# A change to a kernel

A Trainium2 kernel in Tile for eight cores. Each change is traced through the code before it is run; then its result is given, and at the end why.

## The inputs

From the reference program:

~~~python
D_MODEL = 1024
BATCH = 1
SEQ = 2048
DEPTH = 1
DEC_BATCH = 1
DEC_SEQ = 512
PAST_LEN = 128
N_MIXERS = 4
D_FF = 4 * D_MODEL
EPS = 1e-6
POOL_WINDOWS = (2, 4, 8, 16)
N_POOL_GROUPS = len(POOL_WINDOWS)
POOL_GROUP = D_MODEL // N_POOL_GROUPS
CONV_WIDTH = 31
SGU_WIDTH = D_MODEL
SGU_HEADS = 4
SGU_HEAD_DIM = SGU_WIDTH // SGU_HEADS
SGU_CHUNK = 128
FNET_GROUPS = 4
FNET_GROUP = D_MODEL // FNET_GROUPS
N_POOL_LAYERS = (DEPTH - 0 + N_MIXERS - 1) // N_MIXERS
N_CONV_LAYERS = (DEPTH - 1 + N_MIXERS - 1) // N_MIXERS
N_SGU_LAYERS = (DEPTH - 2 + N_MIXERS - 1) // N_MIXERS
N_FNET_LAYERS = (DEPTH - 3 + N_MIXERS - 1) // N_MIXERS
kernel_name = "interleaved_pool_conv_sgu_fourier_encoder"
_drawn_inputs = setup_float32
def setup_float32(seed: int = 0) -> dict:
    key = jax.random.key(0)
    ks = jax.random.split(key, 32)
    D = D_MODEL
    def nrm(k, shape, scale):
        return jax.random.normal(k, shape, jnp.float32) * scale
    def gain(k, shape):
        return 1.0 + 0.05 * jax.random.normal(k, shape, jnp.float32)
    return {
        "x_prompt": nrm(ks[0], (BATCH, SEQ, D), 1.0),
        "x_sample": nrm(ks[1], (DEC_BATCH, DEC_SEQ, D), 1.0),
        "norm_mix_g": gain(ks[2], (DEPTH, D)),
        "norm_mlp_g": gain(ks[3], (DEPTH, D)),
        "w_up": nrm(ks[4], (DEPTH, D, D_FF), D ** -0.5),
        "w_down": nrm(ks[5], (DEPTH, D_FF, D), D_FF ** -0.5),
        "final_norm_g": gain(ks[6], (D,)),
        "pool_w": nrm(ks[7], (N_POOL_LAYERS, N_POOL_GROUPS, POOL_GROUP, POOL_GROUP), POOL_GROUP ** -0.5),
        "pool_scale": gain(ks[8], (N_POOL_LAYERS, D)),
        "conv_w_in": nrm(ks[9], (N_CONV_LAYERS, D, 2 * D), D ** -0.5),
        "conv_b_in": nrm(ks[10], (N_CONV_LAYERS, 2 * D), 0.02),
        "conv_dw": nrm(ks[11], (N_CONV_LAYERS, CONV_WIDTH, D), CONV_WIDTH ** -0.5),
        "conv_dw_b": nrm(ks[12], (N_CONV_LAYERS, D), 0.02),
        "conv_ln_g": gain(ks[13], (N_CONV_LAYERS, D)),
        "conv_ln_b": nrm(ks[14], (N_CONV_LAYERS, D), 0.02),
        "conv_w_out": nrm(ks[15], (N_CONV_LAYERS, D, D), D ** -0.5),
        "conv_b_out": nrm(ks[16], (N_CONV_LAYERS, D), 0.02),
        "sgu_w_in": nrm(ks[17], (N_SGU_LAYERS, D, 2 * SGU_WIDTH), D ** -0.5),
        "sgu_b_in": nrm(ks[18], (N_SGU_LAYERS, 2 * SGU_WIDTH), 0.02),
        "sgu_ln_g": gain(ks[19], (N_SGU_LAYERS, SGU_WIDTH)),
        "sgu_ln_b": nrm(ks[20], (N_SGU_LAYERS, SGU_WIDTH), 0.02),
        "sgu_ws": nrm(ks[21], (N_SGU_LAYERS, SGU_HEADS, SGU_CHUNK, SGU_CHUNK), SGU_CHUNK ** -0.5),
        "sgu_bs": gain(ks[22], (N_SGU_LAYERS, SGU_HEADS, SGU_CHUNK)),
        "sgu_w_out": nrm(ks[23], (N_SGU_LAYERS, SGU_WIDTH, D), SGU_WIDTH ** -0.5),
        "sgu_b_out": nrm(ks[24], (N_SGU_LAYERS, D), 0.02),
        "fnet_w_out": nrm(ks[25], (N_FNET_LAYERS, D, D), D ** -0.5),
        "fnet_b_out": nrm(ks[26], (N_FNET_LAYERS, D), 0.02),
    }
def setup_float32(seed=0):
    import zlib
    import numpy as np
    out = dict(_drawn_inputs(seed))
    spreads = {}
    factors = {}
    for name, (base, spread) in spreads.items():
        noise = np.random.default_rng([zlib.crc32(name.encode()), seed]).standard_normal(out[name].shape)
        drawn = base * np.exp(spread * noise) if base else spread * noise
        out[name] = __import__('jax').numpy.asarray(drawn.astype(out[name].dtype))
    for name, factor in factors.items():
        out[name] = (out[name] * factor).astype(out[name].dtype)
    return out
def setup_inputs():
    return {k: jnp.asarray(v).astype(jnp.bfloat16) for k, v in setup_float32(0).items()}
~~~

## The kernel

This version passes the check below.

~~~python
from contextlib import ExitStack
import ml_dtypes
import numpy as np
import concourse.bass as bass
from concourse import mybir
from concourse.libnrt import PhysicalAddress, get_dma_mask_from_physical, physical_to_logical_core_id
D = 1024
F = 4096
S_P = 2048
S_S = 512
NP_ = 256
NS_ = 64
NT = NP_ + NS_
WINS = (2, 4, 8, 16)
EPS = 1e-6
KT = D // 128
FT = F // 128
DS = D // 2 + 1
ROWS = (128, 128, 112)
REACH = (((0, 136, 0),), ((120, 256, 0),), ((0, 8, 0), (248, 320, 8)))
WID = (136, 136, 80)
PITCH = (144, 144, 80)
BOFF = (0, 4 * PITCH[0], 4 * (PITCH[0] + PITCH[1]))
NBAND = 4 * sum(PITCH)
TOEP = 144
NSTAT = 4 * TOEP
NEND = 4 * WID[2] + NS_
def input_shard_spec():
    return {}
def _rank0_of(arm):
    first = arm.logical - arm.logical % 8
    for k in range(128):
        if physical_to_logical_core_id(k, arm.node_id_4) == first:
            return PhysicalAddress.from_phys(k, node_id=arm.node_id_4)
    raise AssertionError(first)
def _inside(g, t, lo, hi, win):
    a, b = np.maximum(t - win // 2, lo), np.minimum(t + win // 2, hi)
    return (g >= a) & (g < b), b - a
def _table():
    r, t = np.arange(128)[:, None], np.arange(TOEP)[None] - 8
    stat = [_inside(r, t, -999, 999, win)[0] / win - (r == t) for win in WINS]
    ends = np.zeros((8, ROWS[2], NEND), np.float32)
    for pid in range(8):
        own = 256 * pid
        rows_s = min(max(64 * pid - 8, 0), S_S - 80) + np.arange(80)[:, None]
        rows_p = np.concatenate([max(own - 8, 0) + np.arange(16), min(own + 248, S_P - 16) + np.arange(16)])[:, None]
        cols_s = 64 * pid + np.arange(64)[None]
        cols_p = own + np.concatenate([np.arange(8), 248 + np.arange(8)])[None]
        mine = (rows_p >= own) & (rows_p < own + 256)
        for w, win in enumerate(WINS):
            o = w * WID[2]
            full, cnt = _inside(rows_s, cols_s, 0, S_S, win)
            ends[pid, :80, o + 16:o + 80] = full / cnt - (rows_s == cols_s)
            full, cnt = _inside(rows_p, cols_p, 0, S_P, win)
            ends[pid, 80:, o:o + 16] = full / cnt - mine * _inside(rows_p, cols_p, -9999, 9999, win)[0] / win
        ends[pid, :80, 4 * WID[2]:] = rows_s == cols_s
    return np.concatenate(stat, 1).astype(ml_dtypes.bfloat16), ends.astype(ml_dtypes.bfloat16)
def kernel(tc, ins, outs):
    nc = tc.nc
    bf, f32 = mybir.dt.bfloat16, mybir.dt.float32
    AF, OP = mybir.ActivationFunctionType, mybir.AluOpType
    ENG = mybir.EngineType
    ts = bass.ts
    stat_np, ends_np = _table()
    stat_t = nc.inline_tensor(stat_np, name="band_table")
    ends_t = nc.inline_tensor(ends_np, name="ends_table")
    x_p, x_s = ins["x_prompt"][0], ins["x_sample"][0]
    w_up = ins["w_up"][0].rearrange("(k p) f -> p k f", p=128)
    w_dn = ins["w_down"][0].rearrange("(k p) d -> p k d", p=128)
    pool_w = ins["pool_w"][0].rearrange("g (c p) e -> p (g c) e", p=128)
    out_p, out_s = outs[0][0], outs[1][0]
    with ExitStack() as st:
        E = st.enter_context
        c = E(tc.sbuf_pool(name="c", bufs=1))
        wup_pool = E(tc.sbuf_pool(name="wup", bufs=5))
        wk = E(tc.sbuf_pool(name="wk", bufs=3))
        ps = E(tc.psum_pool(name="ps", bufs=8))
        pro = tc.sbuf_pool(name="pro", bufs=1)
        pr = pro.__enter__()
        def bank():
            return ps.tile([128, 512], f32, name="mm")
        pw = pr.tile([128, 8, 256], bf, name="pw")
        gv = pr.tile([24, 128], bf, name="gv")
        scb = pr.tile([128, D], bf, name="scb")
        xt = [pr.tile([128, D], bf, name=f"xt{r}") for r in range(3)]
        stat = c.tile([128, NSTAT], bf, name="stat")
        ends = pr.tile([ROWS[2], NEND], bf, name="ends")
        ident = c.tile([128, 128], bf, name="ident")
        nc.gpsimd.memset(ident[:], 0.0)
        nc.gpsimd.affine_select(out=ident[:], in_=ident[:], compare_op=OP.not_equal, fill=1.0, base=0, pattern=[[-1, 128]], channel_multiplier=1)
        ident = ident[:]
        for i, n in enumerate(("norm_mix_g", "norm_mlp_g")):
            nc.gpsimd.dma_start(out=gv[8 * i:8 * i + 8], in_=ins[n][0].rearrange("(k p) -> k p", p=128))
        nc.gpsimd.dma_start(out=gv[16:24], in_=ins["final_norm_g"].rearrange("(k p) -> k p", p=128))
        for arm in tc.SwitchCoreId([ENG.SP]):
            rank = arm.logical % 8
            own, s0 = 256 * rank, min(max(64 * rank - 8, 0), S_S - 80)
            before, after = max(own - 8, 0), min(own + 248, S_P - 16)
            nc.sync.dma_start(out=xt[0][:], in_=x_p[own:own + 128, :])
            nc.sync.dma_start(out=xt[1][:], in_=x_p[own + 128:own + 256, :])
            nc.sync.dma_start(out=xt[2][0:80], in_=x_s[s0:s0 + 80, :])
            nc.sync.dma_start(out=xt[2][80:96], in_=x_p[before:before + 16, :])
            nc.sync.dma_start(out=xt[2][96:112], in_=x_p[after:after + 16, :])
            nc.sync.dma_start(out=scb[0:32, 0:512], in_=ins["pool_scale"][0:1, 0:512].to_broadcast([32, 512]))
            nc.sync.dma_start(out=stat[:], in_=stat_t[:, :])
            nc.sync.dma_start(out=ends[:], in_=ends_t[rank])
        nc.sync.dma_start(out=pw[:, 0:4], in_=pool_w[:, 0:4])
        nc.sync.dma_start(out=scb[:, 512:D], in_=ins["pool_scale"][0:1, 512:D].to_broadcast([128, 512]))
        nc.sync.dma_start(out=pw[:, 4:8], in_=pool_w[:, 4:8])
        wub = []
        wdn = c.tile([128, FT, D], bf, name="wdn")
        def load_up(b):
            t = wup_pool.tile([128, KT, 512], bf, name="wub")
            for h in range(2 if b < 3 else 1):
                ks = slice(4 * h, 4 * h + 4) if b < 3 else slice(0, KT)
                nc.sync.dma_start(out=t[:, ks], in_=w_up[:, ks, ts(b, 512)])
            wub.append(t)
        for b in range(FT // 4):
            load_up(b)
        for h in range(2):
            for b in range(4):
                nc.sync.dma_start(out=wdn[:, ts(b, 8), ts(h, 512)], in_=w_dn[:, ts(b, 8), ts(h, 512)])
        g3b = c.tile([128, D], bf, name="g3b")
        nc.sync.dma_start(out=g3b[:], in_=ins["final_norm_g"].rearrange("(o d) -> o d", o=1).to_broadcast([128, D]))
        warm = c.tile([128, 512], bf, name="warm")
        nc.vector.memset(warm[:], 1.0)
        ones = warm[:, 0:128]
        epst = c.tile([128, 1], f32, name="epst")
        nc.vector.memset(epst[:], EPS)
        ssq = pr.tile([128, 6], f32, name="ssq")
        nc.vector.memset(ssq[:], 1.0)
        rest = pr.tile([128, 3], f32, name="rest")
        rms = pr.tile([128, 4], f32, name="rms")
        nc.scalar.activation(out=rms[:, 3:4], in_=epst[:], func=AF.Sqrt)
        gcol = c.tile([128, 24], f32, name="gcol")
        pws = pr.tile([128, 8, 256], bf, name="pws")
        diag = c.tile([128, KT, 128], bf, name="diag")
        junk = pr.tile([128, D], bf, name="junk")
        junk2 = [pr.tile([128, 640], bf, name=f"junk2_{r}") for r in range(3)]
        s1 = pr.tile([128, 3], f32, name="s1")
        band = pr.tile([128, NBAND], bf, name="band")
        dT = pr.tile([128, KT, NT], bf, name="dT")
        sq2 = pr.tile([128, KT, NT], bf, name="sq2")
        pad = [c.tile([128, 128], bf, name=f"pad{i}") for i in range(4)]
        x2g = c.tile([128, KT, NT], bf, name="x2g")
        x2r = c.tile([128, KT, NT], bf, name="x2r")
        a2T = c.tile([128, FT, NT], bf, name="a2T")
        xtok = [c.tile([128, KT, 128], bf, name=f"xtok{i}") for i in range(2)]
        s2b = c.tile([128, NT], f32, name="s2b")
        rms2 = c.tile([128, NT], f32, name="rms2")
        def dve_square(r, part, a, b):
            nc.vector.scalar_tensor_tensor(out=junk2[r][0:ROWS[r], 0:b - a], in0=xt[r][0:ROWS[r], a:b], scalar=1.0,
                                           in1=xt[r][0:ROWS[r], a:b], op0=OP.mult, op1=OP.mult,
                                           accum_out=ssq[0:ROWS[r], part:part + 1])
        def act_square(r, part, a, b):
            nc.scalar.activation(out=junk[0:ROWS[r], a:b], in_=xt[r][0:ROWS[r], a:b], func=AF.Square,
                                 accum_out=ssq[0:ROWS[r], part:part + 1])
        def invert(r):
            nc.vector.reciprocal(s1[0:ROWS[r], r:r + 1], rms[0:ROWS[r], r:r + 1])
        def scale_band(r, w0, w1):
            n = ROWS[r]
            to = band[0:n, BOFF[r] + w0 * PITCH[r]:BOFF[r] + w1 * PITCH[r]]
            if r < 2:
                to = to.rearrange("p (w c) -> p w c", w=w1 - w0)[:, :, 0:WID[r]]
                fr = stat[:, w0 * TOEP:w1 * TOEP].rearrange("p (w c) -> p w c", w=w1 - w0)[:, :, 8 - 8 * r:8 - 8 * r + WID[r]]
            else:
                fr = ends[:, w0 * WID[2]:w1 * WID[2]]
            nc.vector.tensor_scalar(out=to, in0=fr, scalar1=s1[0:n, r:r + 1], scalar2=None, op0=OP.mult)
        with tc.manual_schedule(engines={ENG.PE, ENG.DVE, ENG.Activation, ENG.Pool}):
            wp = bank()
            def spin(n):
                for i in range(n):
                    nc.tensor.matmul(wp[:], lhsT=ones, rhs=warm[:], start=True, stop=True)
            for p in range(32, 128, 32):
                nc.gpsimd.tensor_copy(scb[p:p + 32, 0:512], scb[0:32, 0:512])
            def scale_pool(eng, a, n, half=None):
                cols = slice(0, 256) if half is None else ts(half, 128)
                eng.tensor_tensor(
                    out=pws[:, a:a + n, cols].rearrange("p (g c) e -> p g c e", c=2),
                    in0=pw[:, a:a + n, cols].rearrange("p (g c) e -> p g c e", c=2),
                    in1=scb[:, 128 * a:128 * (a + n)].rearrange("p (g c e) -> p g c e", g=n // 2, c=1)[:, :, :, cols].to_broadcast([128, n // 2, 2, 256 if half is None else 128]),
                    op=OP.mult)
            px, pd = {}, {}
            def place(e, homes=None, rs=(0, 1, 2)):
                if e not in px:
                    px[e] = [(0, NT, home[e] if e < 2 else bank(), 0)] if homes is None else [(0, 192, homes[0], 320), (192, NT, homes[1], 320)]
                for r in rs:
                    a, b = ((0, 128), (128, 256), (256, 320))[r]
                    for lo, hi, t, at in px[e]:
                        l, h = max(lo, a), min(hi, b)
                        if l >= h:
                            continue
                        rhs = ident[:, l - a:h - a] if r < 2 else ends[0:80, 4 * WID[2]:]
                        n = ROWS[r] if r < 2 else 80
                        nc.tensor.matmul(t[:, at + l - lo:at + h - lo], lhsT=xt[r][0:n, ts(e, 128)], rhs=rhs,
                                         start=(l == lo and e != 4), stop=False, skip_group_check=True)
            pd[5] = wp
            for k in range(2, 5):
                pd[k] = bank()
            home = [bank(), bank()]
            early = ((0, None), (1, None), (2, (pd[2], pd[3])), (3, (pd[4], pd[5])), (4, home))
            pd[0], pd[1] = bank(), bank()
            spin(6)
            for r in range(2):
                if r:
                    spin(1)
                for e, homes in early:
                    place(e, homes, (r,))
            def root(r):
                n = ROWS[r]
                nc.scalar.activation(out=rms[0:n, r:r + 1], in_=ssq[0:n, 2 * r:2 * r + 1], func=AF.Sqrt, scale=1.0 / D, bias=rest[0:n, r:r + 1])
            def share(r):
                n = ROWS[r]
                nc.vector.tensor_scalar(out=rest[0:n, r:r + 1], in0=ssq[0:n, 2 * r + 1:2 * r + 2], scalar1=1.0 / D, scalar2=EPS, op0=OP.mult, op1=OP.add)
            act_square(0, 0, 0, 512)
            dve_square(0, 1, 512, D)
            share(0)
            act_square(1, 2, 0, 448)
            dve_square(1, 3, 448, D)
            root(0)
            act_square(2, 4, 0, 608)
            dve_square(2, 5, 608, D)
            share(1)
            share(2)
            gps = pd[0][:, NT:NT + 24]
            nc.tensor.matmul(gps, lhsT=gv[:], rhs=ident[0:24, 0:24], start=True, stop=True, skip_group_check=True)
            for e, homes in early:
                place(e, homes, (2,))
            root(1)
            root(2)
            nc.scalar.activation(out=gcol[:], in_=gps, func=AF.Copy)
            invert(0)
            scale_band(0, 0, 4)
            invert(1)
            invert(2)
            scale_band(1, 0, 1)
            scale_band(2, 0, 4)
            scale_band(1, 1, 4)
            scale_pool(nc.vector, 0, 2, 0)
            scale_pool(nc.gpsimd, 0, 2, 1)
            for h in range(2):
                scale_pool(nc.gpsimd, 2, 2, h)
            for g in range(2, 4):
                scale_pool(nc.gpsimd, 2 * g, 2)
            def pooled(k, r):
                for i, (a, b, o) in enumerate(REACH[r]):
                    o += BOFF[r] + (k // 2) * PITCH[r]
                    nc.tensor.matmul(pd[k][:, a:b], lhsT=xt[r][0:ROWS[r], ts(k, 128)], rhs=band[0:ROWS[r], o:o + b - a],
                                     start=(r == 0 and k not in (2, 3, 4, 5)), stop=(r == 2 and i == 1), skip_group_check=True)
            def drain_pooled(k):
                if k % 2:
                    nc.scalar.activation(out=dT[:, k], in_=pd[k][:, 0:NT], func=AF.Copy, scale=gcol[:, k:k + 1])
                else:
                    nc.vector.tensor_scalar(out=dT[:, k], in0=pd[k][:, 0:NT], scalar1=gcol[:, k:k + 1], scalar2=None, op0=OP.mult)
            def fold(b, a):
                nc.vector.tensor_tensor(out=sq2[:, a], in0=sq2[:, a], in1=sq2[:, b], op=OP.add)
            def mix(e):
                g = e // 2
                for cc in range(2):
                    for lo, hi, t, at in px[e]:
                        nc.tensor.matmul(t[:, at:at + hi - lo], lhsT=pws[:, 2 * g + cc, ts(e % 2, 128)], rhs=dT[:, 2 * g + cc, lo:hi],
                                         start=False, stop=(cc == 1), skip_group_check=True)
            def settle(e):
                for lo, hi, t, at in px[e]:
                    nc.scalar.activation(out=x2r[:, e, lo:hi], in_=t[:, at:at + hi - lo], func=AF.Copy)
                nc.vector.tensor_scalar(out=x2g[:, e], in0=x2r[:, e], scalar1=gcol[:, 8 + e:9 + e], scalar2=None, op0=OP.mult)
                if e % 2 or e == 6:
                    nc.vector.tensor_tensor(out=sq2[:, e], in0=x2r[:, e], in1=x2r[:, e], op=OP.mult)
                else:
                    nc.gpsimd.tensor_tensor(out=sq2[:, e], in0=x2r[:, e], in1=x2r[:, e], op=OP.mult)
            for k in range(6):
                pooled(k, 0)
            for ks in ((0, 1), (2, 3, 4, 5)):
                for r in (1, 2):
                    for k in ks:
                        pooled(k, r)
                        if r == 2:
                            drain_pooled(k)
            zz = []
            def up_k(ft, k):
                b = wub[ft // 4]
                nc.tensor.matmul(zz[ft][:, 0:NT], lhsT=b[:, k, ts(ft % 4, 128)], rhs=x2g[:, k], start=(k == 0), stop=(k == KT - 1))
            def more_pooled(k):
                pd[k] = bank()
                for r in range(3):
                    pooled(k, r)
                drain_pooled(k)
            mix(0)
            mix(1)
            more_pooled(6)
            settle(0)
            settle(1)
            mix(2)
            settle(2)
            more_pooled(7)
            mix(3)
            settle(3)
            zz.append(bank())
            zz.append(bank())
            for k in range(KT):
                for ft in range(2):
                    up_k(ft, k)
                for e in {1: (4,), 2: (5,), 3: (6, 7)}.get(k, ()):
                    if e > 4:
                        place(e)
                    mix(e)
                    settle(e)
            for j in range(4, KT):
                nc.gpsimd.tensor_scalar(out=diag[:, j], in0=ident, scalar1=gcol[:, 16 + j:17 + j], scalar2=None, op0=OP.mult)
            for t in pad:
                nc.gpsimd.memset(t[:], 0.0)
            def up_evac(ft):
                t = wk.tile([128, NT], bf, name="relu")
                nc.vector.scalar_tensor_tensor(out=t[:], in0=zz[ft][:, 0:NT], scalar=0.0, in1=s2b[:], op0=OP.max, op1=OP.mult)
                nc.scalar.activation(out=a2T[:, ft], in_=t[:], func=AF.Square)
            def up(ft):
                zz.append(bank())
                for k in range(KT):
                    up_k(ft, k)
            fold(7, 6)
            fold(5, 4)
            fold(6, 4)
            fold(3, 2)
            fold(1, 0)
            fold(2, 0)
            fold(4, 0)
            up(2)
            up(3)
            q = bank()
            nc.tensor.matmul(q[:, 0:NT], lhsT=ones, rhs=sq2[:, 0], start=True, stop=True)
            nc.scalar.activation(out=rms2[:], in_=q[:, 0:NT], func=AF.Sqrt, scale=1.0 / D, bias=epst[:])
            nc.vector.reciprocal(s2b[:], rms2[:])
            for ft in range(4):
                up_evac(ft)
            blocks = [(ci, bd, bt) for ci in range(2) for bd in range(4) for bt in range(4)]
            for ft in range(4, FT):
                up(ft)
                up_evac(ft)
                for ci, bd, bt in blocks[32 * (ft - 4) // (FT - 4):32 * (ft - 3) // (FT - 4)]:
                    t0 = 128 * ci + 32 * bt
                    nc.vector.transpose(out=xtok[ci][32 * bt:32 * bt + 32, :, 32 * bd:32 * bd + 32],
                                        in_=x2r[32 * bd:32 * bd + 32, :, t0:t0 + 32])
            pro.__exit__(None, None, None)
            rvp = E(tc.sbuf_pool(name="rvp", bufs=1, reuse_waits="tile"))
            near = [rvp.tile([128, 3, D], bf, name=f"near{i}") for i in range(2)]
            far = [rvp.tile([128, 4, D], bf, name=f"far{i}") for i in range(2)]
            near.append(rvp.tile([128, 2, DS], f32, name="near2"))
            far.append(rvp.tile([128, 2, DS], f32, name="far2"))
            os_near = rvp.tile([128, 2, D], bf, name="os_near")
            os_far = rvp.tile([128, 2, D], bf, name="os_far")
            ysend = rvp.tile([64, DS], f32, name="ysend")
            ysend_y = ysend[:].bitcast(bf)
            nc.gpsimd.memset(near[2][:], 0.0)
            nc.gpsimd.memset(far[2][:], 0.0)
            shared = [t[:] for t in near + far]
            cc = E(tc.collective(replica_groups=[list(range(8))], shared_outs=shared, sems=7))
            GROUPS = (((1, 2, 3, 4, 5, 6, 7),), ((1, 2), (3, 4, 5), (6, 7)), ((1, 2), (3, 4, 5), (6, 7)))
            FIRST = (0, 1, 4)
            def slot(ci, r):
                if ci < 2:
                    return near[ci][:, r - 1] if r < 4 else far[ci][:, r - 4]
                if r < 4:
                    return near[2][64:128, 0] if r == 3 else near[2][64 * (r - 1):64 * r, 1]
                return far[2][64 * (r % 2):64 * (r % 2) + 64, (r - 4) // 2]
            def send(ci, src, a, b, first=False, last=False):
                for arm in tc.SwitchCoreId([ENG.Pool]):
                    rank = arm.logical % 8
                    if rank == 0:
                        if first:
                            cc.wait_entry_barrier(synchronizes=shared)
                        if last:
                            for g, ranks in enumerate(GROUPS[ci]):
                                cc.wait_inc(cc.sems[FIRST[ci] + g], (3 if ci == 2 else 1) * sum(16 if r < 4 else 8 for r in ranks),
                                            acquire=[near[0][:], far[0][:]] if ci == 0 else [slot(ci, r) for r in ranks])
                        continue
                    to = _rank0_of(arm)
                    dst = slot(ci, rank)[:, a:b]
                    sem = cc.sems[FIRST[ci] + [g for g, ranks in enumerate(GROUPS[ci]) if rank in ranks][0]]
                    cc.remote_dma(dst, src[:, a:b], remote_sem=sem, pid=to.pnc, routing_id=to.rid,
                                  dma_engine_mask=get_dma_mask_from_physical(arm.pa.phys, to.phys))
            def store(*pairs):
                for arm in tc.SwitchCoreId([ENG.SP]):
                    if arm.logical % 8 == 0:
                        for to, fr in pairs:
                            nc.sync.dma_start(out=to, in_=fr)
            def gather(ci, yo):
                send(ci, yo, 0, D, first=(ci == 0), last=True)
                dst = out_p.rearrange("(r c p) d -> c p r d", c=2, p=128)[ci]
                if ci == 0:
                    store((dst[:, 0], yo[:]), (dst[:, 1:4], near[0][:]), (dst[:, 4:8], far[0][:]))
                else:
                    store((dst[:, 0], yo[:]), (dst[:, 1:3], near[1][:, 0:2]), (dst[:, 3], near[1][:, 2]),
                          (dst[:, 4:6], far[1][:, 0:2]), (dst[:, 6:8], far[1][:, 2:4]))
            def down(j, c0, n, mid):
                m = bank()
                fuse = c0 == 256 and j == KT - 1
                if fuse:
                    nc.tensor.matmul(m[:, 0:n], lhsT=ident, rhs=x2r[:, j, c0:c0 + n], start=True, stop=False)
                for f in range(FT):
                    nc.tensor.matmul(m[:, 0:n], lhsT=wdn[:, f, ts(j, 128)], rhs=a2T[:, f, c0:c0 + n],
                                     start=(f == 0 and not fuse), stop=(f == FT - 1))
                    if f == 20 and mid:
                        mid()
                u = wk.tile([128, 128], bf, name="u") if n == 128 else pad[j % 2]
                sq = pad[2] if fuse else wk.tile([128, 128], bf, name="sq")
                if fuse:
                    nc.scalar.activation(out=sq[:, 0:n], in_=m[:, 0:n], func=AF.Square)
                    nc.scalar.activation(out=u[:, 0:n], in_=m[:, 0:n], func=AF.Copy)
                else:
                    nc.vector.tensor_tensor(out=u[:, 0:n], in0=m[:, 0:n], in1=x2r[:, j, c0:c0 + n], op=OP.add)
                    nc.scalar.activation(out=sq[:, 0:n], in_=u[:, 0:n], func=AF.Square)
                return u, sq
            def add_up(j, sq, acc):
                if j == 0:
                    nc.gpsimd.tensor_copy(acc[0][:, 0:64], sq[:, 0:64])
                elif j < KT - 1:
                    nc.gpsimd.tensor_tensor(out=acc[j == KT - 2][:, 0:64], in0=acc[0][:, 0:64], in1=sq[:, 0:64], op=OP.add)
            def to_rows(j, ug, bds):
                to = ysend_y[:, 0:D].rearrange("p (k d) -> p k d", d=128)
                for bd in bds:
                    for bt in range(2):
                        nc.vector.transpose(out=to[32 * bt:32 * bt + 32, j - 1:j + 1, 32 * bd:32 * bd + 32],
                                            in_=ug[32 * bd:32 * bd + 32, :, 32 * bt:32 * bt + 32])
            def post(j, u, sq, y, ss, acc):
                if j == KT - 1:
                    nc.tensor.matmul(ss[:, 0:1], lhsT=acc[1][:], rhs=ones[:, 0:1], start=True, stop=False)
                    nc.tensor.matmul(ss[:, 0:1], lhsT=sq[:], rhs=ones[:, 0:1], start=False, stop=True)
                nc.tensor.matmul(y[:, ts(j - 4, 128)], lhsT=u[:], rhs=diag[:, j], start=True, stop=True)
            def root3(n, ss):
                r3 = wk.tile([128, 1], f32, name="r3")
                nc.scalar.activation(out=r3[0:n], in_=ss[0:n, 0:1], func=AF.Sqrt, scale=1.0 / D, bias=epst[0:n])
                return r3
            z = c.tile([128, D], bf, name="z")
            zg = c.tile([128, D], bf, name="zg")
            def down_rows(ci):
                yo = c.tile([128, D], bf, name=f"yo{ci}")
                ss = wk.tile([128, 4], f32, name="ss")
                xr = xtok[ci][:].rearrange("p k d -> p (k d)")
                for h in range(2):
                    m = bank()
                    hs = ts(h, 512)
                    for f in range(FT):
                        nc.tensor.matmul(m[:], lhsT=a2T[:, f, ts(ci, 128)], rhs=wdn[:, f, hs], start=(f == 0), stop=(f == FT - 1))
                    nc.vector.tensor_tensor(out=z[:, hs], in0=m[:], in1=xr[:, hs], op=OP.add)
                    nc.scalar.activation(out=yo[:, hs], in_=z[:, hs], func=AF.Square, accum_out=ss[:, h:h + 1])
                    eng = nc.vector if h else nc.gpsimd
                    eng.tensor_tensor(out=zg[:, hs], in0=z[:, hs], in1=g3b[:, hs], op=OP.mult)
                    if h == 0:
                        nc.vector.tensor_scalar(out=ss[:, 2:3], in0=ss[:, 0:1], scalar1=1.0 / D, scalar2=EPS, op0=OP.mult, op1=OP.add)
                r3 = wk.tile([128, 1], f32, name="r3")
                nc.scalar.activation(out=r3[:], in_=ss[:, 1:2], func=AF.Sqrt, scale=1.0 / D, bias=ss[:, 2:3])
                def rest():
                    s3 = wk.tile([128, 1], f32, name="s3")
                    nc.vector.reciprocal(s3[:], r3[:])
                    nc.scalar.activation(out=yo[:, 0:512], in_=zg[:, 0:512], func=AF.Copy, scale=s3[:])
                    nc.vector.tensor_scalar(out=yo[:, 512:1024], in0=zg[:, 512:1024], scalar1=s3[:], scalar2=None, op0=OP.mult)
                    gather(ci, yo)
                return rest
            def scale_rows(eng, to, fr, h=None):
                s3 = fr[:, D // 2:DS]
                fr = fr.bitcast(bf)[:, 0:D] if h is None else fr.bitcast(bf)[:, ts(h, 512)]
                if eng is nc.scalar:
                    eng.activation(out=to, in_=fr, func=AF.Copy, scale=s3)
                else:
                    eng.tensor_scalar(out=to, in0=fr, scalar1=s3, scalar2=None, op0=OP.mult)
            def sample_post(j, y, ss):
                if j == 5:
                    nc.scalar.activation(out=ysend_y[:, 512:768], in_=y[0:64, 0:256], func=AF.Copy)
                elif j == 6:
                    nc.scalar.activation(out=ysend_y[:, 768:896], in_=y[0:64, 256:384], func=AF.Copy)
                    send(2, ysend, 256, 448)
                elif j == 7:
                    r3 = root3(64, ss)
                    nc.vector.tensor_copy(ysend_y[:, 896:D], y[0:64, 384:512])
                    nc.vector.reciprocal(ysend[:, D // 2:DS], r3[0:64])
                    send(2, ysend, 448, DS, last=True)
                    dst = out_s.rearrange("(s q) d -> q s d", q=128)
                    scale_rows(nc.vector, os_near[0:64, 0], ysend[:])
                    for h in range(2):
                        scale_rows(nc.vector, os_near[:, 1, ts(h, 512)], near[2][:, 1], h)
                    scale_rows(nc.scalar, os_near[64:128, 0], near[2][64:128, 0])
                    for h in range(2):
                        scale_rows(nc.vector, os_far[:, h], far[2][:, h])
                    store((out_s[0:64], os_near[0:64, 0]), (out_s[64:192, 0:512], os_near[:, 1, 0:512]),
                          (out_s[64:192, 512:D], os_near[:, 1, 512:D]), (dst[:, 2], os_far[:, 0]),
                          (out_s[192:256], os_near[64:128, 0]), (dst[:, 3], os_far[:, 1]))
            down_rows(0)()
            later = [down_rows(1)]
            pend = None
            y = bank()
            ss = bank()
            acc = (wk.tile([128, 128], f32, name="acc"), pad[3])
            ug = ready = None
            for j in range(KT):
                u, sq = down(j, 256, 64, pend)
                pend = None
                while later:
                    later.pop()()
                add_up(j, sq, acc)
                if ready:
                    to_rows(*ready)
                    ready = None
                    if j == 4:
                        send(2, ysend, 0, 256)
                if j < 4:
                    if j % 2 == 0:
                        ug = wk.tile([128, 2, 64], bf, name="ug")
                    nc.scalar.activation(out=ug[:, j % 2], in_=u[:, 0:64], func=AF.Copy, scale=gcol[:, 16 + j:17 + j])
                    if j % 2:
                        ready = (j, ug, range(4))
                    continue
                def pend(a=(j, u, sq, y, ss, acc)):
                    post(*a)
                    sample_post(a[0], y, ss)
            pend()
~~~

## The check

Each version is built for the chip and then run in the instruction-level simulator with its race detector on. The run must end, and the outputs must be finite and agree with the reference within bounds. A version can fail by a data race, a semaphore race, a deadlock, NaN or inf, wrong values, a read of memory that it has not written, or a refusal by the build. The simulator fills memory that was never written with NaN and refuses most reads of bytes that still belong to an earlier tile. Tile gives a tile its slot at its first write; tiles of one tag take their slots in the order in which the code first writes them, while other ready work may be reordered; a deadlock over slots is found when the kernel is built. The race detector takes semaphore waits and drains, with what follows from them, as order. Queue order serves between TensorE's matmuls and transposes, except in the row-tile case below; on another engine it does not order a compute instruction's write after an earlier compute instruction's read, whatever the distance. It also counts as data races, when nothing orders them, two engines on one PSUM bank and 32-partition quadrant, reads included; two matmuls from different row tiles of one tiling mode into one bank and quadrant; and two Pool instructions in which different Q7 cores both read or both write the same 16 partitions, the cores being counted from each operand's start partition. A wait on an engine's compute instruction covers its earlier compute instructions. Most reads of SBUF or PSUM bytes last written under another tensor's name are refused, padding included.

## Change 1, to the kernel above

~~~diff
--- before.py
+++ after.py
@@ -468,12 +468,11 @@
                     nc.scalar.activation(out=ysend_y[:, 512:768], in_=y[0:64, 0:256], func=AF.Copy)
                 elif j == 6:
                     nc.scalar.activation(out=ysend_y[:, 768:896], in_=y[0:64, 256:384], func=AF.Copy)
-                    send(2, ysend, 256, 448)
                 elif j == 7:
                     r3 = root3(64, ss)
                     nc.vector.tensor_copy(ysend_y[:, 896:D], y[0:64, 384:512])
                     nc.vector.reciprocal(ysend[:, D // 2:DS], r3[0:64])
-                    send(2, ysend, 448, DS, last=True)
+                    send(2, ysend, 256, DS, last=True)
                     dst = out_s.rearrange("(s q) d -> q s d", q=128)
                     scale_rows(nc.vector, os_near[0:64, 0], ysend[:])
                     for h in range(2):
~~~

### Trace

1. The diff has two hunks in `sample_post`.
   - The `j == 6` branch loses `send(2, ysend, 256, 448)`. This touches `ysend` f32 columns 256:448, the slots in `near[2]`/`far[2]`, and remote semaphores `cc.sems[4..6]`.
   - The `j == 7` branch changes `send(2, ysend, 448, DS, last=True)` to start at 256. It touches the same slots and semaphores and carries the last-call wait.

2. Column coverage. `DS = 1024 // 2 + 1 = 513`. The call `send(2, ysend, 0, 256)`, made when `ready` is handled at `j == 4`, moves f32 columns 0:256. The widened call moves 256:513, which is 257 columns. Together they cover 0:513 once, so no byte of a slot goes unsent.

3. Are columns 256:513 written before the widened send? The bf16 view `ysend_y` has two elements per f32 column.
   - `ysend_y[:, 512:768]` at j=5 fills f32 256:384.
   - `ysend_y[:, 768:896]` at j=6 fills 384:448.
   - `ysend_y[:, 896:D]` at j=7 fills 448:512.
   - `nc.vector.reciprocal(ysend[:, D // 2:DS], ...)` fills column 512.

   All four lines precede the send in program order, and Tile tracks reads of `ysend` against its writers. The operand is in bounds: `ysend` is [64, 513], and each slot has `DS` columns over 64 partitions.

4. Waits that leave with the removed block. The deleted send held a Pool read of `ysend` 256:448, ordered after the two Activation copies. The widened send reads the same bytes later and takes on that dependency, with the DVE ones added. No later write to `ysend` follows, since `scale_rows(nc.vector, os_near[0:64, 0], ysend[:])` only reads it. No new race arises there.

5. Semaphore counts. Does the receiver still expect what the senders give? On rank 0 with `last`, the wait is
   `cc.wait_inc(cc.sems[FIRST[ci] + g], (3 if ci == 2 else 1) * sum(16 if r < 4 else 8 for r in ranks), ...)`.
   For ci = 2 the groups are (1,2), (3,4,5) and (6,7) on sems 4, 5 and 6.
   - g=0: 3 * (16+16) = 96.
   - g=1: 3 * (16+8+8) = 96.
   - g=2: 3 * (8+8) = 48.

   The diff leaves the factor 3 alone.

6. Size of one increment. For ci = 0 and ci = 1 each rank makes one `remote_dma` and the factor is 1, so one call from r gives 16 if r < 4, otherwise 8. The width of 1024 bf16 columns does not enter the formula, and the three earlier ci=2 calls of 256, 192 and 65 columns were likewise each counted once. A wider single call therefore does not count as two.

7. Calls now made by a sender, run by hand over `for j in range(KT)`.
   - j=1 sets `ready`, handled at j=2: `to_rows` only, because the `if j == 4` guard is false.
   - j=3 sets `ready`, handled at j=4: `send(2, ysend, 0, 256)`, call one.
   - `pend` for j=4 runs inside `down(5)` and has no branch in `sample_post`.
   - `pend` for j=5 runs inside `down(6)`: a copy only.
   - `pend` for j=6 runs inside `down(7)`: now a copy only.
   - The final `pend()` for j=7 gives call two.

   Totals are two calls per rank: sem 4 reaches 2 * 32 = 64, sem 5 reaches 2 * 32 = 64, sem 6 reaches 2 * 16 = 32.

8. Could another send supply the rest? `FIRST = (0, 1, 4)` gives ci=0 sem 0 and ci=1 sems 1 to 3, and only ci=2 uses 4 to 6. `sems=7` leaves no further user. The shortfalls of 32, 32 and 16 are never filled.

9. Effect on rank 0. Its Pool queue stops at the first wait, 64 against 96. The `scale_rows` reads of `near[2]` and `far[2]` and the sample stores depend on that acquire. The Trainium skill on hangs names an unsatisfiable semaphore wait as a usual cause. Every engine that needs those slots waits behind it.

10. Weighing. Coverage, bounds and producers all close. The count does not: rank 0 waits for three arrivals per sender and two come, on every schedule. No wrong value can precede this, because the sample stores that need the slots cannot start. The forecast is a hang at the ci=2 `wait_inc`, whether reported by the build or by the stopped run.

Verdict before the run: it deadlocks (chance of passing: 2 in 100).

### Result

The version deadlocked.

~~~text
concourse.bass_interp.DeadlockException: Deadlock detected!
 Core 0 deadlocked waiting for Sem96 (barrier_Pool_Activation_PE_DVE_SP_gather), sem=1 is_ge 4 in instruction I-24782
 Core 0 deadlocked waiting for Sem106 (collective_5_88), sem=64 is_ge 96 in instruction I-34348
~~~

## Trying a fix

Steps 5 to 8 of the trace already found this fault. Core 0's line for Sem106 (collective_5_88), sem=64 is_ge 96, fits the factor 3 in `cc.wait_inc` against two sends per rank: 2 * 32 arrives where 3 * 32 is announced. The factor has to become 2 for ci = 2.

~~~diff
--- before.py
+++ after.py
@@ -371,5 +371,5 @@
                         if last:
                             for g, ranks in enumerate(GROUPS[ci]):
-                                cc.wait_inc(cc.sems[FIRST[ci] + g], (3 if ci == 2 else 1) * sum(16 if r < 4 else 8 for r in ranks),
+                                cc.wait_inc(cc.sems[FIRST[ci] + g], (2 if ci == 2 else 1) * sum(16 if r < 4 else 8 for r in ranks),
                                             acquire=[near[0][:], far[0][:]] if ci == 0 else [slot(ci, r) for r in ranks])
                         continue
~~~

With factor 2 the three groups announce 64, 64 and 32, exactly what the calls for columns 0:256 and 256:DS bring, so both parts must land before the slots are read. All of `ysend` is written before the wider send reads it, and nothing rewrites it. The factor stays 1 for ci 0 and 1. The remaining risk is that a 257-column transfer has some unseen limit of its own, or that the gather barrier waited for something else; both look small. Chance of passing: 95 in 100.

The patched version passed the check.

The pass confirms that two sends per rank with the factor 2 complete and give values within bounds; the patched version was not run on a chip. The patch cures the fault: the announced totals now equal what arrives, and the acquired slots still wait for both parts. It adds no order and takes back nothing of the change, and the one line covers all three groups. The early transfer of columns 256:448 stays given up, as in the change.

## Why change 1 failed

The rule is that the total announced for a remote semaphore must not exceed calls per sender times the increment of a call, summed over the senders. A lower total does not hang, but here it could let the slots be read before every part has landed. The first half comes from the code and the message, the second from the code alone. Before the change, three calls for columns 0:256, 256:448 and 448:DS matched the factor 3. On a chip the missing count would hang too: the Trainium skill on hangs lists an unsatisfiable semaphore wait (not run).

The trace in hindsight. The forecast was right. Step 7 decided it: two calls per rank, hence 64, 64 and 32 against step 5's 96, 96 and 48; recounted, all six hold. The patched version passed with only the factor changed, which bears this out.

Step 1 is false in "The diff has two hunks": it prints one hunk with two changed places, which alters nothing in the argument.

Step 9 is false in "Its Pool queue stops at the first wait": the declaration executes nothing and holds no engine, and the later reads of the acquired slots wait. It is also too wide in saying that the `scale_rows` reads "and the sample stores depend on that acquire": the store of `out_s[0:64]` reads `os_near[0:64, 0]`, scaled from `ysend` alone.

Step 10 repeats step 9's error in forecasting "a hang at the ci=2 `wait_inc`": what hangs is the later work that needs the count. Step 10 also left open whether build or run would report it; the exception comes from `bass_interp`, with semaphore values, so the simulated run stopped.

To carry over. When sends to a remote semaphore are merged or split, recount the calls per sender against the total that the receiver announces, since each call here adds a fixed 16 or 8 however many columns it carries.
